# A change to a kernel

A Trainium2 kernel in raw Bass. Each change is traced through the code before it is run; then its result is given, and at the end why.

## The inputs

From the reference program:

~~~python
D_MODEL = 1024
BATCH = 1
SEQ = 1024
DEPTH = 2
DEC_BATCH = 8
DEC_SEQ = 8
PAST_LEN = 1024
PAGE_SIZE = 128
N_EVEN = (DEPTH + 1) // 2
N_ODD = DEPTH // 2
H_A = 8
HD_A = 64
W_A = H_A * HD_A
H_B = 8
BW_B = 64
W_B = H_B * BW_B
CONV_B = 4
C_LRU = 8.0
H_C = 8
CW_C = 128
W_C = H_C * CW_C
CHUNK = 128
D_FF = 3 * D_MODEL
CONV_F = 3
Q_BLOCK = 128
EPS = 1e-6
D_IN_EVEN = 3 * W_A + 2 * W_B
kernel_name = "stickbreak_rglru_chunkmlp_convffn_step"
~~~

The reference program's inputs, by name, type and shape:

~~~text
x_prompt: float32 [1, 1024, 1024]
x_sample: float32 [8, 8, 1024]
cache_k: float32 [1, 80, 128, 8, 64]
cache_v: float32 [1, 80, 128, 8, 64]
state_lru_h: float32 [1, 8, 512]
state_lru_conv: float32 [1, 8, 3, 512]
state_ffn_conv: float32 [2, 8, 2, 3072]
page_table: int32 [8, 8]
g_mix: float32 [2, 1024]
g_ffn: float32 [2, 1024]
w_in_even: float32 [1, 1024, 2560]
g_q: float32 [1, 64]
g_k: float32 [1, 64]
sb_bias: float32 [1, 8]
w_conv_lru: float32 [1, 4, 512]
b_conv_lru: float32 [1, 512]
w_rgate: float32 [1, 8, 64, 64]
b_rgate: float32 [1, 8, 64]
w_igate: float32 [1, 8, 64, 64]
b_igate: float32 [1, 8, 64]
lru_lambda: float32 [1, 8, 64]
w_out_even: float32 [1, 1024, 1024]
w_in_odd: float32 [1, 1024, 2048]
g_v: float32 [1, 1024]
w_spatial: float32 [1, 8, 128, 128]
b_spatial: float32 [1, 8, 128]
w_out_odd: float32 [1, 1024, 1024]
w_gate: float32 [2, 1024, 3072]
w_up: float32 [2, 1024, 3072]
w_ffn_conv: float32 [2, 3, 3072]
b_ffn_conv: float32 [2, 3072]
w_down: float32 [2, 3072, 1024]
~~~

## The kernel

This version passes the check below. Parts that the changes do not touch are left out, as marked.

~~~python
from contextlib import ExitStack
import concourse.bass as bass
from concourse import mybir
F32 = mybir.dt.float32
F32R = mybir.dt.float32r
BF16 = mybir.dt.bfloat16
ACT = mybir.ActivationFunctionType
ALU = mybir.AluOpType
P = 128
D = 1024
KT = D // P
SEQ = 1024
NSEQ, SLEN = 8, 8
NS = NSEQ * SLEN
CH = 364
T = 3 * CH
USED = SEQ + NS
PAGE, PAGES = 128, 8
# ... lines 19 to 59 left out
    def split_hi(self, act, n, half, par, free=None, dst=None):
# ... lines 61 to 88 left out
def dense(pe, bank, pairs, x_ready=None, freed=None):
    last = len(pairs) - 1
    mm = None
    for k, (w_hi, w_lo, x_hi, x_lo) in enumerate(pairs):
        for step, (w, x) in enumerate(((w_hi, x_hi), (w_lo, x_hi), (w_hi, x_lo))):
# ... lines 94 to 101 left out
class Core:
    def __init__(self, nc, ctx, dram):
# ... lines 104 to 109 left out
        self.ones = sb("all_ones", [P, P])
        self.par = sb("params", [P, 76])
        self.w = Weights(nc, ctx)
        self.ps = ctx.enter_context(nc.psum_tensor("psum_all", [P, 8, 512], F32))
# ... lines 114 to 140 left out
def square_slab(weight, col):
    return weight.rearrange("(k p) n -> p k n", p=P)[:, :, bass.ds(col, P)]
class Load:
# ... lines 144 to 147 left out
        self.core, self.row_tiles, self.prow, self.crow, self.hrow, self.sm = core, row_tiles, prow, crow, hrow, sm
# ... lines 149 to 194 left out
    def small_rows(self, pool):
# ... lines 196 to 210 left out
        pool.dma_start(self.core.bias[:, :], dr["sb_bias"].to_broadcast((P, 8))).then_inc(small_in, 16)
    def gpsimd(self, pool):
        core, w, const_ready, masks_ready = self.core, self.core.w, self.const_ready, self.masks_ready
        pool.sem_inc(w.s_lo, 2)
        pool.memset(core.ident[:, :], 0.0).then_inc(const_ready, 1)
        pool.memset(core.ones[:, :], 1.0).then_inc(const_ready, 1)
# ... lines 217 to 236 left out
        core = self.core
# ... lines 238 to 272 left out
        core = self.core
# ... lines 274 to 288 left out
    def scalar(self, act, norm, third_slab):
# ... lines 290 to 312 left out
        for i, t in enumerate((0, 1, 2, 3, 8)):
# ... lines 314 to 321 left out
    def vector(self, dve, norm):
        core, w = self.core, self.core.w
# ... lines 324 to 351 left out
        for i, t in enumerate((4, 5, 6, 7)):
# ... lines 353 to 355 left out
        core, sm, exp_ready = self.core, self.sm, self.exp_ready
# ... lines 357 to 387 left out
class Norm:
    PARTS = ((0, 384), (384, T))
    def __init__(self, core, tag, act_hi, act_lo, sums, roots, diagonals, junk, gain):
        self.core, self.hi, self.lo, self.sums, self.roots = core, act_hi, act_lo, sums, roots
# ... lines 392 to 420 left out
    def roots_act(self, act):
# ... lines 422 to 430 left out
        for c, (a, b) in enumerate(CUT_USED):
            act.wait_ge(self.s_mm, c + 1)
            act.copy(self.core.rb[:, a:b], self.core.ps[:, 6 + c % 2, 0:b - a]).then_inc(self.s_rb, 1)
    def rows_pe(self, pe):
        for c, (a, b) in enumerate(CUT_USED):
            pe.wait_ge(self.s_diagonal, 3 * c + 3)
            out = self.core.ps[:, 6 + c % 2, :]
            if c < 2:
                mm = pe.matmul(out[:, 0:b - a], self.core.ones[:, :], self.diagonals[:, a:b], start=True, stop=True)
            else:
                pe.wait_ge(self.s_rb, 1)
                pe.matmul(out[:, 0:SEQ - a], self.core.ones[:, :], self.diagonals[:, a:SEQ], start=True, stop=True)
                mm = pe.matmul(out[:, SEQ - a:b - a], self.core.ones[0:NS, :], self.diagonals[0:NS, SEQ:b],
# ... lines 444 to 451 left out
SIDE = (
# ... lines 453 to 466 left out
def side_items(step):
    for slot, items in enumerate(SIDE):
        if (step, slot) == (2, 11):
            items += (("input", -1),)
        for kind, which in items:
# ... lines 472 to 474 left out
            if kind == "gain" and (slot == 10) != (step == -1):
# ... lines 476 to 487 left out
            yield slot if step < 3 else 0, kind, which, group
# ... lines 489 to 494 left out
            n = (qb + 1) * P
            if n <= 512:
                units.append((pair, qb, 0, n, True, True, True))
            else:
                units.append((pair, qb, 512, n - 512, True, True, False))
                units.append((pair, qb, 0, 512, False, False, True))
    return units
def cached_items(slot):
    u, part = (slot - 1) // 3, (slot - 1) % 3
    if not 0 <= u < 4:
        return []
    keys = [[("K", 2 * u + a, 2 * c + h) for c in range(4) for h in range(2)] for a in range(2)]
    done = u > 0
    if part == 0:
        split = [("split", "q", 4)] if u == 3 else []
        return keys[0] + [("W", u - 1, h) for h in range(3) if done] + [("Z", 2 * u, 0)] + split
# ... lines 511 to 517 stand in the diff
    return range(len(SIDE) + (step == 3))
def slot_order(step, slot, units):
    per = len(units) // 4
    u = per * step + slot
    first = [("L", u, 0), ("L", u, 1)] if 0 <= u < len(units) else []
    turned = [("T", u - 1, 0), ("T", u - 1, 1)] if u > 0 else []
    opened = [("O", u - 1, 0)] if u > 0 and units[u - 1][5] else []
    items = [(kind, which, group) for s, kind, which, group in side_items(step) if s == slot]
# ... lines 526 to 531 stand in the diff
    def __init__(self, units):
        self.bank, self.before, self.at, self.emptied, self.edges = {}, {}, {}, {}, []
        last, count = {}, dict(lane=0, ring=0, tail=0, dve=0, act=0, filled=0, closed=0)
        edges = 0
        for u in units:
            edges += 2 * (not u[4])
            self.edges.append(edges)
        order = [(step, key) for step in range(-1, 4) for slot in slots_of(step)
                 for key in slot_order(step, slot, units)]
        order += [(3, ("W", 3, h)) for h in (2, 1, 0)]
        for step, key in order:
            kind, n, h = key
            if kind in ("x", "q", "k", "v", "g", "r", "i", "qs", "ks", "vt", "kt"):
                bank = count["lane"] if count["lane"] < 2 * LANES else count["lane"] % LANES
                count["lane"] += 1
            elif kind == "K" and n % 2 == 0 and h in (0, 1, 4, 5):
                bank = 3 + h % 2
            elif kind in ("L", "T", "K", "W", "P") and step == 3:
# ... lines 550 to 558 left out
            elif kind == "Z":
                if n % 2:
                    continue
                for half in range(2):
                    self.bank["Z", n // 2, half] = 3 + half
                    self.before["Z", n // 2, half] = last.get(3 + half)
                    last[3 + half] = ("Z", n // 2, half)
                    self.emptied["Z", n // 2, half] = (("kept_s", n + 2), ("taken_s", n + 2))
# ... lines 567 to 587 left out
def phase_even(core, mix, k_sample, spill):
    core.phase = "_even"
# ... lines 590 to 592 left out
    NU, PER = len(units), len(SIDE)
    KEYS, NEW = PAGES * PAGE, PAGES * PAGE + SLEN
    with ExitStack() as ctx:
# ... lines 596 to 603 left out
        xc, rt, it, at = (spare[:, k, :] for k in range(2, 6))
# ... lines 605 to 614 left out
        xs = sb("xb_sample", [P, NSEQ, 3 + SLEN])
        hf = sb("h0_term", [P, NSEQ])
# ... lines 617 to 621 left out
        wtr_s = spare[:, 0, 0:PAGES * P].rearrange("p (g r) -> p g r", g=PAGES)
        keep_s, take_s = xb[:, 0:NEW], flat(vtok[0][:, :, :])[:, 0:NEW]
        qd = nb[:, 0:4 * NSEQ * 32].rearrange("p (c s r) -> p c s r", c=4, s=NSEQ)
        table = sb("page_table", [1, NSEQ * PAGES], mybir.dt.int64)
        cst = sb("block_constants", [P, 16])
        row_bias = sb("row_bias", [P, 2])
        sel = sb("query_selector", [P, 4, SLEN])
        own = sb("own_blocks", [P, 2, 2])
        zn = sb("new_logits", [P, 4, SLEN])
        vn_odd = sb("v_new_odd", [SLEN, 512])
        softplus_steps = sb("softplus_steps", [P, 8, 4])
        with ExitStack() as proj:
            act_hi = proj.enter_context(nc.sbuf_tensor("in_hi_even", [P, KT, T], F32R))
            act_lo = proj.enter_context(nc.sbuf_tensor("in_lo_even", [P, KT, T], F32R))
        row_tiles = [mix[:, t, 0:D] for t in range(8)] + [flat(take_all)[0:NS, 0:D]]
        small_rows = flat(vtok[0])
        intake = Load(core, row_tiles, small_rows[0:74, 0:P], small_rows[0:24, P:P + 512],
                      small_rows[0:8, P + 512:P + 1024], softplus_steps)
        pages = sb("pages", [P, 4 * 4, T])
        def kp(q, g):
# ... lines 642 to 647 stand in the diff
        row_sums = kst.rearrange("p a t c -> p (a t c)")
        norm = Norm(core, "_even", act_hi, act_lo, row_sums[:, 0:9], row_sums[:, 16:25], flat(vtok[1]),
                    (nb, xb), lambda k: core.g_mix(0, k))
        filled, read_dve, read_act = sem("filled"), sem("read_by_dve"), sem("read_by_act")
        squared, scale_ready, normed, xc_ready, decay_ready, tanh_ready = (sem(n) for n in (
            "squared", "scale_ready", "normed", "xc_ready", "decay_ready", "tanh_ready"))
        m_ready, root_ready, gelu_ready, h_ready, mixed = (sem(n) for n in (
            "m_ready", "root_ready", "gelu_ready", "h_ready", "mixed"))
        bd_in, bd_zero, spilled, k_out0, k_out1, v_out, z_last = (sem(n) for n in (
            "bd_in", "bd_zero", "x_spilled", "k_out_even", "k_out_odd", "v_out", "last_logits_half"))
        kept, taken, scanned, edged, weighted, pv_done, o_out = (sem(n) for n in (
            "kept", "taken", "scanned", "edged", "weighted", "pv_done", "o_out"))
        bias_ready, dve_step, pk_tr, st_ready, stored = (sem(n) for n in (
            "bias_ready", "dve_step", "pk_tr", "st_ready", "stored"))
        tab_in, made, cst_in, bias_in, own_in, sel_ready, qd_ready = (sem(n) for n in (
            "table_in", "made", "cst_in", "bias_in", "own_in", "sel_ready", "qd_ready"))
        new_done, new_read, qk_done, kept_s, taken_s, after_done, w_ready, pv_s, om_ready, fin_done, o_stored = (
            sem(n) for n in ("new_qk_done", "new_read", "qk_done", "kept_s", "taken_s", "after_done", "w_ready",
                             "pv_s", "om_ready", "fin_done", "o_stored"))
        k_in = [sem(f"k_in{q}") for q in range(4)]
        v_in = [sem(f"v_in{a}") for a in range(2)]
        vn_in = [sem(f"vn_in{a}") for a in range(2)]
        k_out = (k_out0, k_out1)
        emptied_by = dict(dve=read_dve, act=read_act, kept=kept, taken=taken, o_out=o_out, st_ready=st_ready,
                          kept_s=kept_s, taken_s=taken_s)
# ... lines 673 to 675 left out
        def bank(key, a, b, rows=P):
# ... lines 677 to 680 left out
        def wait_filled(eng, key):
            eng.wait_ge(filled, banks.at[key])
        def wait_emptied(eng, key):
            for who, count in banks.emptied[key]:
                eng.wait_ge(emptied_by[who], count)
# ... lines 686 to 688 left out
        def _(sp):
# ... lines 690 to 702 left out
            def gates(j):
                if j:
                    wait_filled(sp, ("i", 2, j - 1))
                for g, name in enumerate(("w_rgate", "w_igate")):
# ... lines 707 to 716 left out
            def store_keys(j, chunks):
                cols = slice(j * P, (j + 1) * P)
                for c in chunks:
                    wait_emptied(sp, ("kt", c, j))
                    slot = (3 * j + c) % 2
                    if c < 2:
                        sp.dma_start(k_rows[:, 3 * c:3 * c + 3, cols], kst[:, slot, :, :]).then_inc(k_out[slot], 16)
                    else:
                        sp.dma_start(k_rows[:, 6:8, cols], kst[:, slot, 0:2, :]).then_inc(k_out[slot], 16)
                        sp.dma_start(k_new[:, cols], kst[0:NS, slot, 2, :]).then_inc(k_out[slot], 16)
# ... lines 727 to 731 left out
            k_cache, v_cache = (dr[name][0].rearrange("n t h d -> n t (h d)") for name in ("cache_k", "cache_v"))
            v_rows_new = dr["v_sample"][0].rearrange("s t h d -> s t (h d)")
            number = {}
            def read_number(s, pg):
                number[s, pg] = sp.value_load(table[:, bass.ds(s * PAGES + pg, 1)].bitcast(mybir.dt.int32)[0:1, 0:1],
                                              min_val=0, max_val=k_cache.shape[0] - 1)
            for j in range(4):
                for kind in "kvg" if j else "vg":
                    slab(kind, j)
                if j == 0:
                    sp.dma_start(table[:, :], dr["page_table"].rearrange("(o s) p -> o (s p)", o=1)).then_inc(tab_in, 16)
                    for r in range(16):
                        head = 2 * (r // 4) + r % 2
                        sp.dma_start(row_bias[8 * r:8 * r + 8, 0:1],
                                     dr["sb_bias"][:, head:head + 1].to_broadcast((8, 1))).then_inc(bias_in, 16)
# ... lines 747 to 755 left out
                if j == 2:
                    sp.wait_ge(tab_in, 16)
                    for s in range(4):
                        for pg in range(PAGES):
                            read_number(s, pg)
                elif j == 3:
                    for s in range(4, 6):
                        for pg in range(PAGES):
                            read_number(s, pg)
                store_keys(j, range(3 if j < 3 else 2))
                if j < 3:
                    store_values(j)
            def key_pages(u, half):
                for h in range(2):
                    q = 2 * half + h
                    s = 2 * u + half
                    if u:
                        wait_filled(sp, ("K", s - 2, 6 + h))
                    for g in range(4):
                        pg = 4 * h + g
# ... lines 776 to 793 stand in the diff
            store_keys(3, (2,))
            store_values(3)
            wait_emptied(sp, ("g", 2, 3))
            for u in range(4):
                if u < 3:
                    key_pages(u + 1, 0)
                value_pages(u)
                if u < 3:
                    key_pages(u + 1, 1)
                if u < 2:
                    for pg in range(PAGES):
                        read_number(6 + u, pg)
            sp.wait_ge(st_ready, 1)
            sp.dma_start(dr["lru_h_prompt"][0], st[0:1, :]).then_inc(stored, 16)
            sp.dma_start(dr["lru_h_sample"][0], st[1:9, :]).then_inc(stored, 16)
            sp.dma_start(dr["lru_conv_prompt"][0, 0], st[9:12, :]).then_inc(stored, 16)
            sp.dma_start(dr["lru_conv_sample"][0].rearrange("s j c -> (s j) c"), st[12:36, :]).then_inc(stored, 16)
# ... lines 811 to 819 left out
        def in_order(step, slot):
            return slot_order(step, slot, units)
        @block.tensor
        def _(pe):
# ... lines 824 to 826 left out
            def project(key, middle=None):
# ... lines 828 to 834 left out
                for k in range(KT):
# ... lines 836 to 838 left out
                    for s, (wt, xt) in enumerate(((w.hi, act_hi), (w.lo, act_hi), (w.hi, act_lo))):
# ... lines 840 to 855 left out
            def first_slab():
                for k in range(KT):
                    pe.wait_ge(norm.s_lo, KT + k + 1)
                    col = slice(k * P, (k + 1) * P)
                    for s, (wt, xt) in enumerate(((w.hi, act_hi), (w.lo, act_hi), (w.hi, act_lo))):
# ... lines 861 to 880 left out
            def rows(key):
# ... lines 882 to 887 left out
                for q, (t, m) in enumerate(tiles_of(c)):
# ... lines 889 to 891 left out
            def logits(u):
# ... lines 893 to 895 left out
                for h in range(2):
# ... lines 897 to 899 left out
                    mm = pe.matmul(bank(key, 0, n), mix[b:b + HD, pair, qb * P:(qb + 1) * P],
                                   kt[pair % 2][b:b + HD, lo:lo + n], start=True, stop=not diagonal,
                                   skip_group_check=True)
                    if not diagonal:
                        mm.then_inc(filled, 1)
                if diagonal:
                    for h in range(2):
                        pe.matmul(bank(("L", u, h), n - P, n), core.ident16[:, :], core.unseen[:, :], start=False,
                                  stop=True, skip_group_check=True).then_inc(filled, 1)
# ... lines 909 to 920 left out
            opened = {}
            def values(u):
                pair, qb, lo, n, _, opens, closes = units[u]
                if u % PER == 0:
                    wait_emptied(pe, ("vt", 2, pair))
                if opens:
                    opened[pair, qb] = ("O", u, 0)
                    free(("O", u, 0))
                o = banks.bank[opened[pair, qb]]
                wait_emptied(pe, ("T", u, 0))
                wait_emptied(pe, ("T", u, 1))
                for q in range(n // P):
                    for h in range(2):
                        b = h * HD
                        mm = pe.matmul(core.ps[b:b + HD, o, 0:P], vtok[pair % 2][:, lo // P + q, b:b + HD],
                                       wtr[:, h, q * P:(q + 1) * P], start=opens and q == 0,
                                       stop=closes and q == n // P - 1, skip_group_check=True)
                mm.then_inc(pv_done, 1)
# ... lines 939 to 944 left out
            def cached_keys(s, part):
                key = ("K", s, part)
# ... lines 947 to 949 left out
                if c == 0:
                    pe.wait_ge(k_in[q], 64 * (s // 2 + 1))
                for g in range(4):
                    mm = pe.transpose(bank(key, g * P, (g + 1) * P), kp(q, g)[:, c * P:(c + 1) * P], core.ident[:, :])
                mm.then_inc(filled, 1)
            def cached_logits(s):
                u, a = s // 2, s % 2
                wait_emptied(pe, ("K", s, 6))
                wait_emptied(pe, ("K", s, 7))
                pe.wait_ge(qd_ready, 5)
                for h in range(2) if s < NSEQ - 1 else (1, 0):
                    if a == 0:
                        free(("Z", u, h))
                    if s == NSEQ - 1 and h == 0:
                        mm.then_inc(z_last, 1)
                    for c in range(4):
                        mm = pe.matmul(core.ps[32 * c:32 * c + 32, 3 + h, :], qd[:, c, s, :],
                                       ktr[:, c, h * 512:(h + 1) * 512], start=a == 0, stop=a == 1,
                                       skip_group_check=True)
                mm.then_inc(qk_done, 1)
            def new_logits():
# ... lines 971 to 974 left out
                pe.matmul(new, core.ident[:, :], cst[:, 0:8].unsqueeze(1).to_broadcast((P, 4, 8)),
                          start=True, stop=False, skip_group_check=True)
                for s in range(NSEQ):
                    for c in range(4):
                        mm = pe.matmul(core.ps[32 * c:32 * c + 32, 7, (s // 2) * 8:(s // 2) * 8 + 8], qd[:, c, s, :],
                                       k_sample[:, c, SLEN * s:SLEN * (s + 1)], start=False, stop=s == NSEQ - 1,
                                       skip_group_check=True)
                mm.then_inc(new_done, 1)
            def cached_weights(u, part):
                key = ("W", u, part)
                free(key)
                pe.wait_ge(w_ready, u + 1 + (u == 3 and part == 0))
                if part == 2:
                    mm = pe.transpose(bank(key, 0, P, SLEN), take_s[:, KEYS:NEW], core.ident[:, :])
                else:
                    for g in range(4):
                        pg = 4 * part + g
                        mm = pe.transpose(bank(key, g * P, (g + 1) * P), take_s[:, pg * P:(pg + 1) * P],
                                          core.ident[:, :])
                mm.then_inc(filled, 1)
            def cached_values(u):
                if u:
                    pe.wait_ge(o_stored, u)
                else:
                    pe.wait_ge(new_read, 1)
                wait_emptied(pe, ("W", u, 2))
                for a in range(2):
                    pe.wait_ge(v_in[a], 128 * (u + 1))
                    pe.wait_ge(vn_in[a], 16 * (u + 1))
                    for pg in range(PAGES):
                        for c in range(4):
                            pe.matmul(core.ps[32 * c:32 * c + 32, 7, a * P:(a + 1) * P],
                                      wtr_s[:, pg, 32 * c:32 * c + 32], vp(a, pg)[:, c * P:(c + 1) * P],
                                      start=pg == 0, stop=False, skip_group_check=True)
                    for c in range(4):
# ... lines 1010 to 1033 stand in the diff
                for a in range(2):
                    mm = pe.matmul(core.ps[:, 7, 256 + a * 32:256 + a * 32 + 32], om[:, a, :],
                                   sel[:, :, :].rearrange("p c q -> p (c q)"), start=True, stop=True)
                mm.then_inc(fin_done, 1)
            intake.tensor(pe, first_chunk, first_rest)
            first_slab()
            for step in range(-1, 4):
                for slot in slots_of(step):
                    u = PER * step + slot
                    pending = u > 0 and step < 3
                    for key in in_order(step, slot):
                        kind, which, part = key
                        if kind == "L" and part == 0:
                            logits(which)
                        elif kind == "T" and part == 0 and step == 3:
                            weights(which)
# ... lines 1050 to 1057 left out
                            gate(key)
                        elif kind in ("qs", "ks"):
                            square_sums(key)
                        elif kind in ("vt", "kt"):
                            rows(key)
                        elif kind == "P":
                            states()
                        elif kind == "N":
                            new_logits()
                        elif kind == "K":
                            cached_keys(which, part)
                        elif kind == "Z":
                            cached_logits(which)
                        elif kind == "W":
                            cached_weights(which, part)
                        elif kind == "V":
# ... lines 1074 to 1084 stand in the diff
            intake.scalar(act, norm, lambda act: w.split_hi(act, 2, 1, 0, (filled, 3)))
            def sigmoids(u, by_head):
                pair, _, _, n, _, _, _ = units[u]
                if u == 0:
                    act.wait_ge(bias_ready, 1)
                if u >= 2:
                    wait_filled(act, ("T", u - 2, 1))
                    act.wait_ge(scanned, 2 * u)
                    if not units[u - 1][4]:
                        act.wait_ge(edged, banks.edges[u - 1])
                both = ((keep, -0.125, kept, nbias), (take, 0.125, taken, core.bias))
                for h, (dst, sign, done, bias) in ([(h, k) for h in range(2) for k in both] if by_head else
                                                   [(h, k) for k in both for h in range(2)]):
                    key = ("L", u, h)
                    if dst is keep:
                        wait_filled(act, key)
                    act.activation(dst[u % 2][h][:, 0:n], bank(key, 0, n), ACT.Sigmoid,
                                   scale=sign, bias=bias[:, 2 * pair + h:2 * pair + h + 1]).then_inc(done, 1)
            def transposed(u):
                n = units[u][3]
                wait_filled(act, ("T", u, 0))
                if u:
                    act.wait_ge(pv_done, u)
                act.copy(wtr[:, 0, 0:n], bank(("T", u, 0), 0, n)).then_inc(read_act, 1)
# ... lines 1109 to 1130 left out
            def cached_keys(s, part):
                wait_filled(act, ("K", s, part))
# ... lines 1133 to 1136 left out
                act.copy(ktr[:, part // 2, 0:512], bank(("K", s, part), 0, 512)).then_inc(read_act, 1)
            def cached_sigmoids(u):
                z = core.ps[:, 3:5, :]
                if u:
                    wait_filled(act, ("W", u - 1, 2))
# ... lines 1142 to 1146 left out
                act.activation(keep_s[:, KEYS:NEW], zn[:, u, :], ACT.Sigmoid, scale=-0.125, bias=row_bias[:, 1:2]
                               ).then_inc(kept_s, 1)
                act.activation(take_s[:, KEYS:NEW], zn[:, u, :], ACT.Sigmoid, scale=0.125, bias=row_bias[:, 0:1]
                               ).then_inc(taken_s, 1)
                if u == 3:
                    for h in (1, 0):
                        act.wait_ge(*((z_last, 1) if h else (qk_done, NSEQ)))
                        keys = slice(512 * h, 512 * h + 512)
                        act.activation(keep_s[:, keys], core.ps[:, 3 + h, :], ACT.Sigmoid, scale=-0.125,
                                       bias=row_bias[:, 1:2]).then_inc(kept_s, 1)
                        act.activation(take_s[:, keys], core.ps[:, 3 + h, :], ACT.Sigmoid, scale=0.125,
                                       bias=row_bias[:, 0:1]).then_inc(taken_s, 1)
                    return
                act.wait_ge(qk_done, 2 * u + 2)
                act.activation(keep_s[:, 0:KEYS].rearrange("p (h k) -> p h k", h=2), z, ACT.Sigmoid,
                               scale=-0.125, bias=row_bias[:, 1:2]).then_inc(kept_s, 1)
                act.activation(take_s[:, 0:KEYS].rearrange("p (h k) -> p h k", h=2), z, ACT.Sigmoid,
                               scale=0.125, bias=row_bias[:, 0:1]).then_inc(taken_s, 1)
            def cached_weights(u, part):
                key = ("W", u, part)
                wait_filled(act, key)
                if u:
                    act.wait_ge(pv_s, 2 * u)
                if part == 2:
                    act.copy(wtn, bank(key, 0, P, SLEN)).then_inc(read_act, 1)
                else:
                    act.copy(wtr_s[:, 4 * part:4 * part + 4, :].rearrange("p g r -> p (g r)"), bank(key, 0, 512)
                             ).then_inc(read_act, 1)
            def side(key):
# ... lines 1176 to 1225 left out
                elif kind == "K" and group % 2 == 0:
                    cached_keys(which, group)
                elif kind == "W":
                    cached_weights(which, group)
                elif kind == "sigmoid":
                    cached_sigmoids(which)
            for step in range(-1, 4):
                for slot in slots_of(step):
                    for key in in_order(step, slot):
# ... lines 1235 to 1242 left out
            for part in (2, 1, 0):
                cached_weights(3, part)
        @block.gpsimd
        def _(pool):
# ... lines 1247 to 1272 left out
            for step in range(-1, 4):
                for slot in slots_of(step):
                    for kind, which, part in in_order(step, slot):
# ... lines 1276 to 1281 left out
        def _(dve):
# ... lines 1283 to 1289 left out
            def scan(u, h):
                _, _, _, n, diagonal, _, _ = units[u]
                row = keep[u % 2][h][:, 0:n][:, ::-1]
# ... lines 1293 to 1295 left out
                dve.tensor_tensor_scan(row, row, core.ones[:, 0:1].to_broadcast((P, n)),
                                       1.0 if diagonal else keep[(u - 1) % 2][h][:, 0:1], ALU.mult, ALU.mult
                                       ).then_inc(scanned, 1)
            def transposed(u):
                n = units[u][3]
                wait_filled(dve, ("T", u, 1))
                if u:
                    dve.wait_ge(pv_done, u)
                dve.tensor_copy(wtr[:, 1, 0:n], bank(("T", u, 1), 0, n)).then_inc(read_dve, 1)
            opened = {}
            def output(u):
                pair, qb, _, _, _, opens, closes = units[u]
                if opens:
                    opened[pair, qb] = ("O", u, 0)
                if closes:
                    dve.wait_ge(pv_done, u + 1)
                    dve.tensor_copy(mix[:, pair, qb * P:(qb + 1) * P], bank(opened[pair, qb], 0, P)
                                    ).then_inc(o_out, 1)
# ... lines 1314 to 1342 left out
            def conv_sample(i):
# ... lines 1344 to 1352 left out
                for j in (2, 1, 0):
                    o.after()
                    step = dve.scalar_tensor_tensor(xcs, xs[:, :, j:j + SLEN], tap(j), xcs, ALU.mult, ALU.add)
# ... lines 1356 to 1405 left out
                    for a in range(2):
                        col = 16 * a + 8 * h
                        dve.tensor_copy(qd[b:b + HD, :, a::2, col:col + 8], src[:, :, a::2, :]).then_inc(qd_ready, 1)
            def cached_keys(s, part):
                wait_filled(dve, ("K", s, part))
                if s:
                    dve.wait_ge(qk_done, s)
                else:
                    dve.wait_ge(mixed, 4)
                dve.tensor_copy(ktr[:, part // 2, 512:1024], bank(("K", s, part), 0, 512)).then_inc(read_dve, 1)
            def cached_after(u):
                dve.wait_ge(kept_s, 2 * u + 2)
                row = keep_s[:, ::-1]
                dve.tensor_tensor_scan(row, row, core.ones[:, 0:1].to_broadcast((P, NEW)), 1.0, ALU.mult, ALU.mult
                                       ).then_inc(after_done, 1)
                dve.wait_ge(after_done, u + 1)
# ... lines 1422 to 1441 stand in the diff
                    dve.wait_ge(fin_done, u)
                dve.tensor_tensor(om.rearrange("p a (h d) -> p (a h) d", h=2),
                                  core.ps[:, 7, 0:2 * P].rearrange("p (b d) -> p b d", b=4),
                                  own[:, :, :].rearrange("p a h -> p (a h)").unsqueeze(2).to_broadcast((P, 4, HD)),
                                  ALU.mult).then_inc(om_ready, 1)
            def cached_store(u):
                dve.wait_ge(fin_done, u + 1)
                for a in range(2):
                    s = 2 * u + a
                    ins = dve.tensor_copy(mix[:, 0:4, SEQ + SLEN * s:SEQ + SLEN * (s + 1)],
                                          core.ps[:, 7, 256 + 32 * a:288 + 32 * a].rearrange("p (c q) -> p c q", q=SLEN))
                ins.then_inc(o_stored, 1)
            def side(key):
                kind, which, group = key
                if kind in SLABS:
                    evacuate(key)
# ... lines 1458 to 1464 left out
                                             ).then_inc(normed, 1)
                    if r:
                        dve.wait_ge(normed, 2 * group + 2)
                        o.did(dve.tensor_copy(k_sample[:, group, :], kt[group % 2][:, SEQ:SEQ + NS]))
                elif kind == "gain":
                    gain(group)
                elif kind == "input":
                    input_term(group)
                elif kind == "scan":
                    recur(group)
                elif kind == "out":
                    dve.wait_ge(gelu_ready, group + 1)
                    dve.wait_ge(h_ready, group + 1)
                    tile = mix[:, 4 + group, :]
                    dve.tensor_tensor(tile, xc, tile, ALU.mult).then_inc(mixed, 1)
                elif kind == "K" and group % 2:
# ... lines 1481 to 1494 stand in the diff
                    if (step, slot) == (2, 11):
                        queries()
                    order = in_order(step, slot)
                    apart = step == 3 and [key[0] for key in order[0:4]] in (["L", "L", "K", "K"], ["L", "L", "T", "T"])
                    for key in order:
                        if key[0] == "L":
# ... lines 1501 to 1509 stand in the diff
            output(NU - 1)
            cached_masked(3)
            cached_store(3)
    core.slabs += 4 * GROUP
    w.skew += 4 * GROUP
class Squares:
    def __init__(self, core, tag, sq, banks):
        self.core, self.sq, self.sum_banks = core, sq, banks
        def sem(name):
            return core.sem(name + tag)
        self.s_sq, self.s_sum, self.s_mm, self.s_root, self.s_rb = (
            sem(n) for n in ("squares", "sq_sums", "sum_mm", "roots", "rb_ready"))
    def square(self, act, m):
        if m >= 2:
            act.wait_ge(self.s_sum, m - 1)
        act.activation(halves(self.core.rb[:, 0:USED]) if m == 0 else self.square_at(m),
# ... lines 1526 to 1538 left out
    def sums_pe(self, pe, which):
        for c in which:
# ... lines 1541 to 1543 left out
            pe.matmul(self.core.ps[:, self.sum_banks + c % 2, 0:width(c)], self.core.ones[:, :], self.core.rb[:, chunk(c)],
                      start=True, stop=True).then_inc(self.s_mm, 1)
    def roots_act(self, act, which=(0, 1, 2)):
# ... lines 1547 to 1579 left out
        self.core, self.layer, self.par, self.state, self.rows_free = core, layer, par, state, rows_free
# ... lines 1581 to 1595 left out
        ps, ident = self.core.ps, self.core.ident
# ... lines 1597 to 1601 left out
        ps = self.core.ps
# ... lines 1603 to 1608 left out
        self.core, self.src, self.hi, self.lo = core, src, operand[:, :, 0, :], operand[:, :, 1, :]
# ... lines 1610 to 1686 left out
class Ffn(Squares):
# ... lines 1688 to 1691 left out
    GROUPS = (("d", True), ("a", True), ("bb", True), ("a", False), ("bb", False), ("d", True), ("a", False))
# ... lines 1693 to 1695 left out
        self.core, self.layer, self.mem, self.buf, self.params = core, layer, mem, buf, params
# ... lines 1697 to 1734 left out
    def sums_pe(self, pe, which):
# ... lines 1736 to 1738 left out
        for c in which:
            out = self.core.ps[:, self.sum_bank(c), 0:width(c)]
            pe.matmul(out, self.core.ones[:, :], self.core.rb[:, chunk(c)], start=True, stop=False,
                      skip_group_check=True)
            a, b = c * CH, c * CH + width(c)
            for h in range(2):
                lo, hi = max(a, HALF * h), min(b, HALF * (h + 1))
                if lo < hi:
                    mm = pe.matmul(out[:, lo - a:hi - a], self.core.ones[:, :], late[:, h, lo - HALF * h:hi - HALF * h],
                                   start=False, stop=True, skip_group_check=True)
# ... lines 1749 to 1965 left out
    def multiply(self, pe, n, i, x_low=None):
        name, first = self.GROUPS[i]
# ... lines 1968 to 1972 left out
        mm = None
        for at, (q, s) in enumerate(order):
# ... lines 1975 to 1977 left out
            for h in range(2):
                mm = pe.matmul(self.core.ps[:, b + h, 0:HB], wt[:, q * P:(q + 1) * P], xt[:, q, HB * h:HB * (h + 1)],
                               start=first and at == 0, stop=at == len(order) - 1, skip_group_check=True)
# ... lines 1981 to 2009 left out
    def tensor(self, pe, before=None, behind=None):
# ... lines 2011 to 2194 left out
    def tile_dve(self, dve, m):
        for which, (i, h) in enumerate(((B21, 0), (B22, 1)) if m % 2 else ((B11, 0),)):
# ... lines 2197 to 2262 left out
    def add_out(self, dve, n, i):
        dve.wait_ge(self.product, self.done(n, i))
        dve.wait_ge(self.act_out, 4 * n + {1: 1 if n else 2, 4: 3, 6: 4}[i])
        if i == 6:
            dst = self.target(n, 1).rearrange("p (c h n) -> p c h n", c=2, h=2)
            src = self.group("a").unsqueeze(1).to_broadcast((P, 2, 2, HB))
# ... lines 2269 to 2308 left out
    def add_residual(self, dve, n, i):
# ... lines 2310 to 2319 left out
        if i == 6:
            dst = low[:, 0:USED].rearrange("p (c h n) -> p c h n", c=2, h=2)
            src = self.group("a").unsqueeze(1).to_broadcast((P, 2, 2, HB))
# ... lines 2323 to 2475 left out
class Rows:
    def __init__(self, core, ffn, ys, ysample):
        self.core, self.ffn, self.ys, self.ysample = core, ffn, ys, ysample
        self.turned, self.act_copied, self.dve_copied, self.s_turned, self.s_copied, self.s_stored = (
            core.sem(n + "_rows") for n in ("turned", "act_copied", "dve_copied", "s_turned", "s_copied", "s_stored"))
        self.stored = [core.sem(f"stored{k}_rows") for k in range(3)]
    def tensor(self, pe, m):
# ... lines 2483 to 2492 left out
        for t in range(8) if m < KT - 1 else (5, 6, 7, 0, 1, 2, 3, 4):
# ... lines 2494 to 2498 left out
            if t == 3 or t == (7 if m < KT - 1 else 4):
                mm.then_inc(self.turned, 1)
# ... lines 2501 to 2514 left out
    def scalar(self, act, m):
# ... lines 2516 to 2518 left out
        act.wait_ge(self.turned, 2 * m + 1)
# ... lines 2520 to 2524 left out
    def vector(self, dve, m):
# ... lines 2526 to 2528 left out
        dve.wait_ge(self.turned, 2 * m + 2)
# ... lines 2530 to 2550 left out
class Odd:
    def __init__(self, core, operand, buf, ffn, lead):
        self.core, self.hi, self.lo = core, operand[:, :, 0, :], operand[:, :, 1, :]
# ... lines 2554 to 2571 left out
    def sync(self, sp, next_slabs):
# ... lines 2573 to 2580 left out
        for s in range(NSEQ):
# ... lines 2582 to 2584 left out
        sp.dma_start(b.bs[:, :, :].rearrange("p h t -> p (h t)"), dr["b_spatial"].rearrange("o h t -> o (h t)")
                     .to_broadcast((P, 8 * P))).then_inc(self.rows_in, 16)
        sp.dma_start(b.gv[:, :, :].rearrange("p h t -> p (h t)"), dr["g_v"].to_broadcast((P, 8 * P))
# ... lines 2588 to 2624 left out
    def project(self, pe, h, is_u):
        w, n0 = self.core.w, self.n0
        w.wait_ready(pe, n0 + 2 * h + is_u)
        for c in range(3):
# ... lines 2629 to 2633 left out
            for k in range(KT):
                col = slice(k * P, (k + 1) * P)
                for s, (wm, xm) in enumerate(((w.hi, self.hi), (w.lo, self.hi), (w.hi, self.lo))):
# ... lines 2637 to 2640 left out
    def first(self, pe):
# ... lines 2642 to 2644 left out
        for k in range(KT):
# ... lines 2646 to 2649 left out
            for s, (wm, xm) in enumerate(((w.hi, self.hi), (w.lo, self.hi), (w.hi, self.lo))):
# ... lines 2651 to 2691 left out
    def tensor(self, pe):
        self.first(pe)
# ... lines 2694 to 2704 left out
    def last(self, pe):
# ... lines 2706 to 2709 left out
        for k in range(KT):
# ... lines 2711 to 2713 left out
            for s, (wm, xm) in enumerate(((w.hi, self.hi), (w.lo, self.hi), (w.hi, self.lo))):
# ... lines 2715 to 2721 left out
    def scalar(self, act, out):
        w, n0, b, ps = self.core.w, self.n0, self.buf, self.core.ps
# ... lines 2724 to 2731 left out
        def squares(h):
# ... lines 2733 to 2736 left out
            for i, (t, n) in enumerate(((0, 4), (4, 4), (8, 1))):
# ... lines 2738 to 2780 left out
    def vector(self, dve, out):
        b, ps, rb = self.buf, self.core.ps, self.core.rb
# ... lines 2783 to 2806 left out
        def combine(h):
            for i in range(3):
                if i < 2:
# ... lines 2810 to 2812 left out
                    bias = b.bs[:, h, :].unsqueeze(1).to_broadcast((P, 4, P))
                    dve.wait_ge(self.mix_done, 2 * h + i + 1)
                else:
# ... lines 2816 to 2818 left out
                    bias = b.bs[:, h, 0:SLEN].unsqueeze(1).to_broadcast((P, NSEQ, SLEN))
# ... lines 2820 to 2854 left out
def phase_rest(core, mix, spill, hidden):
    core.phase = ""
# ... lines 2857 to 2871 left out
    mem.xs = at("gate_sample", [P, 2, NSEQ, 2 + SLEN], misc + 1920)
# ... lines 2873 to 3031 left out
        core = Core(nc, ctx, dram)
# ... lines 3033 to 3041 left out
OUTS = [("y_prompt", (1, SEQ, D)), ("y_sample", (NSEQ, SLEN, D)),
        ("k_prompt", (1, 1, SEQ, 8, HD)), ("v_prompt", (1, 1, SEQ, 8, HD)),
        ("k_sample", (1, NSEQ, SLEN, 8, HD)), ("v_sample", (1, NSEQ, SLEN, 8, HD)),
        ("lru_h_prompt", (1, 1, 512)), ("lru_h_sample", (1, NSEQ, 512)),
        ("lru_conv_prompt", (1, 1, 3, 512)), ("lru_conv_sample", (1, NSEQ, 3, 512)),
        ("chunk_v_prompt", (1, 1, P, D)), ("chunk_v_sample", (1, NSEQ, SLEN, D)),
        ("ffn_conv_prompt", (2, 1, 2, FF)), ("ffn_conv_sample", (2, NSEQ, 2, FF))]
# ... lines 3049 to 3052 left out
def kernel(**inputs):
# ... lines 3054 to 3061 left out
        if a.dtype.kind in "iu":
# ... lines 3063 to 3065 left out
    for i, (name, shape) in enumerate(OUTS):
# ... lines 3067 to 3070 left out
~~~

## The check

Each version is built for the chip and then run in the instruction-level simulator with its race detector on. The run must end, and the outputs must be finite and agree with the reference within bounds. A version can fail by a data race, a semaphore race, a deadlock, NaN or inf, wrong values, a read of memory that it has not written, or a refusal by the build. The simulator fills memory that was never written with NaN and refuses most reads of bytes that still belong to an earlier tile. The race detector takes semaphore waits and drains, with what follows from them, as order. Queue order serves between TensorE's matmuls and transposes, except in the row-tile case below; on another engine it does not order a compute instruction's write after an earlier compute instruction's read, whatever the distance. It also counts as data races, when nothing orders them, two engines on one PSUM bank and 32-partition quadrant, reads included; two matmuls from different row tiles of one tiling mode into one bank and quadrant; and two Pool instructions in which different Q7 cores both read or both write the same 16 partitions, the cores being counted from each operand's start partition. A wait on an engine's compute instruction covers its earlier compute instructions. Most reads of SBUF or PSUM bytes last written under another tensor's name are refused, padding included.

## Change 1, to the kernel above

~~~diff
--- before.py
+++ after.py
@@ -511,7 +511,7 @@
     if part == 1:
         return ([("V", u - 1, 0)] if done else [("N", 0, 0)]) + keys[1]
     if u == 3:
-        return [("F", 2, 0), ("Z", 7, 0), ("sigmoid", 3, 0)]
+        return [("Z", 7, 0), ("F", 2, 0), ("sigmoid", 3, 0)]
     last = [("P", 0, 0)] if u == 1 else []
     return [("Z", 2 * u + 1, 0)] + ([("F", u - 1, 0)] if done else []) + [("sigmoid", u, 0)] + last
 def slots_of(step):
@@ -526,6 +526,8 @@
     if step < 3 or slot == 0:
         return first + turned + items + opened
     items = cached_items(slot)
+    if ("Z", 7, 0) in items:
+        return first + items + turned + opened
     early = 4 if any(key[0] == "K" for key in items) else 0
     return first + items[0:early] + turned + items[early:] + opened
 class BankTable:
@@ -642,6 +644,8 @@
             return pages[:, 4 * q + g, 0:512]
         def vp(a, pg):
             return pages[:, PAGES * a + pg, 512:1024]
+        def last_vp(a, pg):
+            return vp(1, pg) if a else kp(pg // 4, pg % 4)
         om = vt[:, 0:2 * P].rearrange("p (a c) -> p a c", a=2)
         wtn = vt[0:SLEN, 2 * P:3 * P]
         vn = [core.rb[0:SLEN, 0:512], vn_odd[:, :]]
@@ -776,18 +780,27 @@
                         sp.dma_start(kp(q, g), k_cache[bass.ds(number[s, pg], 1)].rearrange("o t c -> (o t) c")
                                      ).then_inc(k_in[q], 16)
             def value_pages(u):
+                def page(a, pg, place):
+                    sp.dma_start(place, v_cache[bass.ds(number.pop((2 * u + a, pg)), 1)].rearrange("o t c -> (o t) c")
+                                 ).then_inc(v_in[a], 16)
+                def new_rows(a):
+                    sp.dma_start(vn[a], v_rows_new[2 * u + a]).then_inc(vn_in[a], 16)
+                if u == NSEQ // 2 - 1:
+                    for pg in range(PAGES):
+                        if pg % 4 == 0:
+                            wait_filled(sp, ("K", 2 * u, 6 + pg // 4))
+                        page(0, pg, last_vp(0, pg))
                 for a in range(2):
-                    s = 2 * u + a
                     if u:
-                        sp.wait_ge(pv_s, s - 1)
-                    for pg in range(PAGES):
-                        sp.dma_start(vp(a, pg),
-                                     v_cache[bass.ds(number.pop((s, pg)), 1)].rearrange("o t c -> (o t) c")
-                                     ).then_inc(v_in[a], 16)
+                        sp.wait_ge(pv_s, 2 * u + a - 1)
+                        new_rows(a)
+                    if a or u < NSEQ // 2 - 1:
+                        for pg in range(PAGES):
+                            page(a, pg, vp(a, pg))
                 if u == 0:
                     sp.wait_ge(v_out, 128)
-                for a in range(2):
-                    sp.dma_start(vn[a], v_rows_new[2 * u + a]).then_inc(vn_in[a], 16)
+                    new_rows(0)
+                    new_rows(1)
             wait_filled(sp, ("g", 1, 3))
             key_pages(0, 0)
             key_pages(0, 1)
@@ -1010,24 +1023,23 @@
                         mm = pe.matmul(core.ps[32 * c:32 * c + 32, 7, a * P:(a + 1) * P], wtn[:, 32 * c:32 * c + 32],
                                        vn[a][:, c * P:(c + 1) * P], start=False, stop=True, skip_group_check=True)
                     mm.then_inc(pv_s, 1)
-            def last_values():
+            def last_values(part, a):
                 pe.wait_ge(o_stored, 3)
-                for part in (1, 0):
-                    wait_emptied(pe, ("W", 3, part))
-                    for a in range(2):
-                        if part:
-                            pe.wait_ge(v_in[a], 128 * 4)
-                            pe.wait_ge(vn_in[a], 16 * 4)
-                            for c in range(4):
-                                pe.matmul(core.ps[32 * c:32 * c + 32, 7, a * P:(a + 1) * P], wtn[:, 32 * c:32 * c + 32],
-                                          vn[a][:, c * P:(c + 1) * P], start=a == 0, stop=False, skip_group_check=True)
-                        for pg in range(4 * part, 4 * part + 4):
-                            for c in range(4):
-                                mm = pe.matmul(core.ps[32 * c:32 * c + 32, 7, a * P:(a + 1) * P],
-                                               wtr_s[:, pg, 32 * c:32 * c + 32], vp(a, pg)[:, c * P:(c + 1) * P],
-                                               start=False, stop=part == 0 and pg == 3, skip_group_check=True)
-                        if part == 0:
-                            mm.then_inc(pv_s, 1)
+                wait_emptied(pe, ("W", 3, part))
+                if part:
+                    wait_emptied(pe, ("W", 3, 2))
+                    pe.wait_ge(v_in[a], 128 * 4)
+                    pe.wait_ge(vn_in[a], 16 * 4)
+                    for c in range(4):
+                        pe.matmul(core.ps[32 * c:32 * c + 32, 7, a * P:(a + 1) * P], wtn[:, 32 * c:32 * c + 32],
+                                  vn[a][:, c * P:(c + 1) * P], start=a == 0, stop=False, skip_group_check=True)
+                for pg in range(4 * part, 4 * part + 4):
+                    for c in range(4):
+                        mm = pe.matmul(core.ps[32 * c:32 * c + 32, 7, a * P:(a + 1) * P],
+                                       wtr_s[:, pg, 32 * c:32 * c + 32], last_vp(a, pg)[:, c * P:(c + 1) * P],
+                                       start=False, stop=part == 0 and pg == 3, skip_group_check=True)
+                if part == 0:
+                    mm.then_inc(pv_s, 1)
             def cached_finish(u):
                 pe.wait_ge(om_ready, u + 1)
                 pe.wait_ge(sel_ready, 6)
@@ -1074,11 +1086,16 @@
                             cached_values(which)
                         elif kind == "F":
                             cached_finish(which)
-                    if u > 0:
+                    if 0 < u < NU:
                         values(u - 1)
-            for part in (2, 1, 0):
-                cached_weights(3, part)
-            last_values()
+            cached_weights(3, 2)
+            cached_weights(3, 1)
+            values(NU - 1)
+            last_values(1, 0)
+            cached_weights(3, 0)
+            last_values(1, 1)
+            last_values(0, 0)
+            last_values(0, 1)
             cached_finish(3)
         @block.scalar
         def _(act):
@@ -1422,20 +1439,24 @@
                 dve.wait_ge(taken_s, 2 * u + 2)
                 dve.tensor_tensor(take_s[:, 0:NEW - 1], take_s[:, 0:NEW - 1], keep_s[:, 1:NEW], ALU.mult
                                   ).then_inc(w_ready, 1)
-            def last_after():
-                edge = ((512, NEW, NEW - 1), (0, 512, 512))
-                for half, (a, b, end) in enumerate(edge):
-                    dve.wait_ge(kept_s, 8 + half)
-                    row = keep_s[:, a:b][:, ::-1]
-                    if half:
-                        dve.wait_ge(after_done, 4)
-                    dve.tensor_tensor_scan(row, row, core.ones[:, 0:1].to_broadcast((P, b - a)),
-                                           keep_s[:, b:b + 1] if half else 1.0, ALU.mult, ALU.mult
-                                           ).then_inc(after_done, 1)
-                    dve.wait_ge(after_done, 4 + half)
-                    dve.wait_ge(taken_s, 8 + half)
-                    dve.tensor_tensor(take_s[:, a:end], take_s[:, a:end], keep_s[:, a + 1:end + 1], ALU.mult
-                                      ).then_inc(w_ready, 1)
+            def last_after(half):
+                a, b, end = ((512, NEW, NEW - 1), (0, 512, 512))[half]
+                dve.wait_ge(kept_s, 8 + half)
+                row = keep_s[:, a:b][:, ::-1]
+                if half:
+                    dve.wait_ge(after_done, 4)
+                dve.tensor_tensor_scan(row, row, core.ones[:, 0:1].to_broadcast((P, b - a)),
+                                       keep_s[:, b:b + 1] if half else 1.0, ALU.mult, ALU.mult
+                                       ).then_inc(after_done, 1)
+                dve.wait_ge(after_done, 4 + half)
+                dve.wait_ge(taken_s, 8 + half)
+                dve.tensor_tensor(take_s[:, a:end], take_s[:, a:end], keep_s[:, a + 1:end + 1], ALU.mult
+                                  ).then_inc(w_ready, 1)
+            def last_weights():
+                last_after(0)
+                transposed(NU - 1)
+                cached_store(2)
+                last_after(1)
             def cached_masked(u):
                 dve.wait_ge(pv_s, 2 * u + 2)
                 if u:
@@ -1481,14 +1502,14 @@
                     cached_keys(which, group)
                 elif kind == "V":
                     cached_masked(which)
-                elif kind == "F":
+                elif kind == "F" and which < 2:
                     cached_store(which)
                 elif kind == "sigmoid":
-                    last_after() if which == 3 else cached_after(which)
+                    last_weights() if which == 3 else cached_after(which)
             for step in range(-1, 4):
                 for slot in slots_of(step):
                     u = PER * step + slot
-                    if u > 1:
+                    if u > 1 and (step, slot) != (3, 1):
                         output(u - 2)
                     if (step, slot) == (2, 0):
                         selectors()
@@ -1501,9 +1522,11 @@
                             if key[2] == 0 or not apart:
                                 scan(key[1], key[2])
                         elif key[0] == "T":
-                            if key[2] == 1:
+                            if key[2] == 1 and key[1] < NU - 1:
                                 transposed(key[1])
                         else:
+                            if (step, key[0]) == (3, "out"):
+                                output(u - 1)
                             side(key)
                         if apart and key == order[3]:
                             scan(order[1][1], 1)
~~~

### Trace

1. The hunks, in order.
- H1, `cached_items`, u == 3, part 2: ("Z",7,0) now precedes ("F",2,0). Touches banks 3, 4, 7, `qk_done`, `fin_done`.
- H2, `slot_order`: in that slot the order is first + items + turned + opened. Touches the `BankTable` counts.
- H3: `last_vp(0, pg)` is `kp(pg // 4, pg % 4)`, that is `pages[:, pg, 0:512]`; `last_vp(1, pg)` is `vp(1, pg)`.
- H4, `value_pages`: for u == 3 the a = 0 pages land in the key places; `new_rows(a)` moves behind the `pv_s` wait. Touches `v_in`, `vn_in`, `filled`.
- H5, H6: `last_values(part, a)` is split into four calls, interleaved with `cached_weights(3, ·)` and a deferred `values(NU - 1)`.
- H7: `last_after(half)`, and `last_weights` holding `transposed(NU - 1)` and `cached_store(2)`.
- H8: DVE skips "F" 2 and T(NU-1) in the loop and moves one `output` to the "out" item of step 3.

2. Numbers. Per pair, qb 0..3 give 4 units and qb 4..7 give 8, so PER = 12 and NU = 48. Step 3 has slots 0..12, u = 36 + slot. ("Z",7,0) needs (slot-1)//3 = 3 and part 2, so slot 12, u = 48: `first` is empty and `turned` is T47. Unit 47 is the second half of qb 7 with opens False, so `opened` is empty. The new order is Z7, F2, sigmoid 3, T(47,0), T(47,1).

3. H4, overwrite of the key places. `kp(0, ·)` and `kp(1, ·)` last held sequence 6 (half 0, q = h). Can a value page land while they are still transposed? pg 0 waits `wait_filled(sp, ("K", 6, 6))`, pg 4 waits ("K", 6, 7). Parts run 2c + h, so parts 6 and 7 are the last transposes of h = 0 and h = 1. No later `key_pages(·, 0)` is issued, since u = 3 skips it. The reader waits `v_in[0] >= 128 * 4`; each u still adds 8 × 16, and each `number` is popped once.

4. H4, shared `v_in[0]`. The u = 3, a = 0 pages are now issued before `sp.wait_ge(pv_s, 5)`. PE waits `v_in[0] >= 384` in `cached_values(2)`. Can a u = 3 increment meet that wait? V2 sits in slot 11 (part 1 of u = 3). The K6 items sit in slot 10, part 0. So ("K",6,6) is filled before PE reaches V2, and the new DMAs depend only on K6 and SP's own earlier waits.
SP's sequence is `value_pages(2)`, `key_pages(3, 1)`, `value_pages(3)`. `value_pages(2)` waits `pv_s` 3 and 4, from V1 in slot 8. `key_pages(3, 1)` waits ("K",5,6) and ("K",5,7), also slot 8. None of these says that the u = 2, a = 0 pages have landed.

5. Does anything else order the u = 2 pages of `v_in[0]` before the u = 3 issue? SP never waits on `v_in`. K6 needs `k_in[q] >= 64 * 4`, from `key_pages(3, 0)`, which SP issues before `value_pages(2)`. The PE wait before K6 on this semaphore is V1's `v_in[0] >= 256`. So the eight u = 2 DMAs and the eight u = 3 DMAs may be in flight together on `v_in[0]`. The Trainium skill, "DMA: Bandwidth & Descriptors", states that completion is not FIFO per issuing engine, and that with two DMAs in flight on one semaphore the later one's increments can fill the earlier one's count. The value 384 can thus be made of some u = 2 and some u = 3 increments. In the old code `sp.wait_ge(pv_s, s - 1)` with s = 6 stood before those DMAs; `pv_s` 5 follows V2's own wait for 384. The change moves the pages above that line, and the ambiguity is open. The matmuls of V2 on `vp(0, pg)` then have no sure order after their DMA writes.

6. The order of K6 and V2 on PE comes from the loop over `in_order`; part 0's remaining items are ("W", 2, h), ("Z", 6, 0) and a split, all after `keys[0]`, and part 1 begins with ("V", 2, 0). The lines 947 to 949 of `cached_keys` are left out; they stand earlier than V2 in PE's program and cannot depend on it.

7. H4, `vn`. For u ≥ 1, `new_rows(0)` follows `pv_s >= 2u - 1`, the a = 0 increment of V(u-1), whose last matmul reads `vn[0]`. `new_rows(1)` follows 2u. Each `vn_in[a]` has one DMA in flight, and `v_in[1]` keeps its wait. These close.

8. H1, Z7 before F2. Z7 writes banks 3 and 4; F2 waits `om_ready >= 3` from `cached_masked(2)` in slot 11, which needs `pv_s` 6. Neither depends on the other.

9. H5 to H7, deadlock. PE: Z7, F2, T47, W(3,2), W(3,1), values(47), last_values(1,0), W(3,0), the rest. DVE: `output(46)`, `last_after(0)`, `transposed(47)`, `cached_store(2)`, `last_after(1)`, `output(47)`, masked 3, store 3. ACT: sigmoid 3, T(47,0) copy, W copies 2, 1, 0.
- `last_after(0)` needs `kept_s` 8: three pairs per earlier round give 6, the new-key activation 7, h = 1 gives 8. It raises `w_ready` to 4, which W(3,2) and W(3,1) need.
- `transposed(47)` needs T(47,1) filled and `pv_done` 47, both earlier on PE.
- values(47) needs both T47 copies, which come before anything waiting on it.
- `last_values(1,0)` needs `o_stored` 3 from `cached_store(2)`, which needs `fin_done` 3 from F2.
- W(3,0) needs `w_ready` 5 from `last_after(1)`.
The T47 transposes need unit 47's weights; `weights` is left out, as are the bank choices at lines 550 to 558. The printed waits form no cycle.

10. H5, bank 7 flags. The order within bank 7 is unchanged: (1,0) with `start=True` on the four quadrants, then (1,1), (0,0), (0,1) with `start=False`. The a = 1 columns find their bits cleared and are overwritten first. W(3,0) and values(47) use other banks as far as printed. `pv_s` still ends at 8, and the added wait on ("W",3,2) covers `wtn`.

11. H8, the moved output. Slot 1 of step 3 would call `output(35)`. Now the "out" item in slot 0 (u = 36, all side items yield slot 0 in step 3) calls `output(u - 1)` = `output(35)`, which waits `pv_done >= 36`. PE calls `values(35)` at the end of slot 0, after all slot 0 items. A cycle arises only if a PE item in slot 0 waits on DVE work behind "out". `SIDE` and its filter are left out. Whether exactly one "out" item appears in step 3 cannot be read either; `output(34)` still precedes it, so the `o_out` sequence holds if it does.

12. Weighing. No space or operand rule changes, and the tail's waits close in step 9. The fault that follows from printed lines is step 5: the wait `pe.wait_ge(v_in[a], 128 * (u + 1))` at u = 2, a = 0 can be met by increments from the u = 3 pages, which are no longer behind `pv_s` 5. The unordered read of `vp(0, pg)` follows from it and comes after the wait. Step 11 rests on unseen lines and ranks lower. The forecast is a semaphore race on `v_in[0]`.

Verdict before the run: it fails with a semaphore race (chance of passing: 22 in 100).

### Result

The version failed with a semaphore race.

~~~text
SemaphoreRace: PE (I-5057) waits for semaphore $191 v_in0_even >= 384, which can be met by SP (I-1116) (incremented it to 272), SP (I-1117) (incremented it to 288), SP (I-1118) (incremented it to 304), SP (I-1119) (incremented it to 320), SP (I-1120) (incremented it to 336), SP (I-1121) (incremented it to 352), SP (I-1122) (incremented it to 368), SP (I-1123) (incremented it to 384) and also by SP (I-1177) (incremented it to 400), SP (I-1178) (incremented it to 416), SP (I-1179) (incremented it to 432), SP (I-1180) (incremented it to 448), SP (I-1182) (incremented it to 464), SP (I-1183) (incremented it to 480), SP (I-1184) (incremented it to 496), SP (I-1185) (incremented it to 512): on hardware the wait may pass after either.
~~~

## Trying a fix

Step 5 found it: PE I-5057 is V2's wait for `v_in[0] >= 384`; SP I-1116 to I-1123 are the u = 2 pages, and I-1177 to I-1185 the early u = 3 pages. Counting those on `k_in[0]` and `k_in[1]`, already past their waits, keeps the early loads.

~~~diff
--- before.py
+++ after.py
@@ -781,7 +781,7 @@
                                      ).then_inc(k_in[q], 16)
             def value_pages(u):
-                def page(a, pg, place):
+                def page(a, pg, place, done):
                     sp.dma_start(place, v_cache[bass.ds(number.pop((2 * u + a, pg)), 1)].rearrange("o t c -> (o t) c")
-                                 ).then_inc(v_in[a], 16)
+                                 ).then_inc(done, 16)
                 def new_rows(a):
                     sp.dma_start(vn[a], v_rows_new[2 * u + a]).then_inc(vn_in[a], 16)
@@ -790,5 +790,5 @@
                         if pg % 4 == 0:
                             wait_filled(sp, ("K", 2 * u, 6 + pg // 4))
-                        page(0, pg, last_vp(0, pg))
+                        page(0, pg, last_vp(0, pg), k_in[pg // 4])
                 for a in range(2):
                     if u:
@@ -797,5 +797,5 @@
                     if a or u < NSEQ // 2 - 1:
                         for pg in range(PAGES):
-                            page(a, pg, vp(a, pg))
+                            page(a, pg, vp(a, pg), v_in[a])
                 if u == 0:
                     sp.wait_ge(v_out, 128)
@@ -1029,5 +1029,9 @@
                 if part:
                     wait_emptied(pe, ("W", 3, 2))
-                    pe.wait_ge(v_in[a], 128 * 4)
+                    if a:
+                        pe.wait_ge(v_in[a], 128 * 4)
+                    else:
+                        for q in range(2):
+                            pe.wait_ge(k_in[q], 64 * 5)
                     pe.wait_ge(vn_in[a], 16 * 4)
                     for c in range(4):
~~~

`v_in[0]` now ends at 384, so V2's wait has one meaning. Each of `k_in[0]` and `k_in[1]` gains four pages, 256 to 320, issued after K6's last transposes and so after PE's waits for 256. `last_values(1, 0)` waits for both totals, and part 0 follows it on PE. The new risk is a left-out use of `k_in`; a later fault in the reordered tail or the moved `output` could also have been hidden. Both seem less likely than a pass. Chance of passing: 78 in 100.

The patched version passed the check.

The run confirms that the race on `v_in[0]` is gone and that no second fault shows in the simulator; the patched version was not run on a chip. The patch cures the fault and keeps the early loads. `last_values(1, 0)` reads pages 4 to 7 but waits for all eight, as in the failing version. That `k_in` is free rests partly on left-out lines, `q` in `cached_keys` among them.

## Why change 1 failed

The rule, from the Trainium skill ("DMA: Bandwidth & Descriptors") and in agreement with the message: DMAs in flight together on one semaphore can fill each other's count.

In the passing kernel `sp.wait_ge(pv_s, s - 1)`, value 5, held back the u = 3, a = 0 pages, since V2 raises `pv_s` to 5 after its own wait for 384.

A chip could be harmed: fast engines' later increments can reach 384 while a slow engine's share of `vp(0, pg)` is unwritten. The skill reports such stale reads on trn2; this kernel on a chip is not run.

The trace in hindsight. The forecast was right, by the real cause: step 5 found the pages moved above the `pv_s` 5 wait. Step 9's "three pairs per earlier round give 6" is false as worded: each earlier round adds 2 to `kept_s`, three rounds give 6, and the total 8 stands. Steps 2 (unit 47's place), 3 (`q` in `cached_keys`), 9 (ACT order, `weights`, banks) and 11 (`SIDE`) rested on left-out lines. The patched version keeps the moved `output(u - 1)` and the tail order, which settles the doubts of steps 9 and 11 for the simulator. Step 5's unordered read of `vp(0, pg)` follows from the shared count and is gone there.

To carry over. When a DMA is moved earlier on its queue but keeps its completion semaphore, list each pending wait on that semaphore and check that the increments it does not count still come after that wait, or after the increments that it counts. Transfers ordered after neither can be given another semaphore, such as one whose earlier counts have already been waited for when they are issued.
